# A change to a kernel

A Trainium2 kernel in raw Bass. Each change is traced through the code before it is run; then its result is given, and at the end why.

## The inputs

From the reference program:

~~~python
D_MODEL = 1024
BATCH = 1
SEQ = 512
DEPTH = 2
CHUNK = 128
RET_HEADS = 4
RET_QK_DIM = 128
RET_V_DIM = 256
RET_QK_WIDTH = RET_HEADS * RET_QK_DIM
RET_V_WIDTH = RET_HEADS * RET_V_DIM
GMLP_GROUPS = 4
GMLP_WIDTH = D_MODEL
GMLP_GROUP_DIM = GMLP_WIDTH // GMLP_GROUPS
POOL_WINDOWS = (2, 4, 8, 16)
POOL_GROUPS = 4
POOL_WIDTH = D_MODEL
POOL_GROUP_DIM = POOL_WIDTH // POOL_GROUPS
N_BRANCH = 3
BRANCH_WIDTH = D_MODEL
D_FF = 4 * D_MODEL
N_MOD = 6
ROPE_BASE = 10000.0
EPS = 1e-6
SPLITS = (RET_QK_WIDTH, RET_QK_WIDTH, RET_V_WIDTH, RET_V_WIDTH,
          GMLP_WIDTH, GMLP_WIDTH, POOL_WIDTH, N_BRANCH * D_MODEL)
D_IN = 2 * RET_QK_WIDTH + 2 * RET_V_WIDTH + 2 * GMLP_WIDTH + POOL_WIDTH + N_BRANCH * D_MODEL
N_A_LAYERS = DEPTH // 2
N_B_LAYERS = DEPTH - N_A_LAYERS
A_HEADS = 16
A_HEAD_DIM = D_MODEL // A_HEADS
A_QKV_WIDTH = 3 * A_HEADS * A_HEAD_DIM
Q_BLOCK = 128
B_GROUPS = ((128, 1), (512, 4), (2048, 16))
B_N_GROUPS = len(B_GROUPS)
B_HEADS_PER_GROUP = 8
def setup_inputs(seed=0):
    out = dict(first_inputs(seed))
    for name, value in second_inputs(seed + 1).items():
        if name != "x":
            out[name + "_2"] = value
    return out
def setup_inputs(seed=0):
    import zlib
    import numpy as np
    out = dict(_drawn_inputs(seed))
    spreads = {}
    factors = {'norm1': 4.821,
     'norm2': 3.449,
     'bs_gmlp': 2.72,
     'vnorm_gmlp': 8.0,
     'b_pool': 29.19,
     'kv_norm_g_2': 3.232,
     'ffn_conv_b_2': 2.869}
    for name, (base, spread) in spreads.items():
        noise = np.random.default_rng([zlib.crc32(name.encode()), seed]).standard_normal(out[name].shape)
        drawn = base * np.exp(spread * noise) if base else spread * noise
        out[name] = __import__('jax').numpy.asarray(drawn.astype(out[name].dtype))
    for name, factor in factors.items():
        out[name] = (out[name] * factor).astype(out[name].dtype)
    return out
~~~

## The kernel

This version passes the check below. Parts that the changes do not touch are left out, as marked.

~~~python
from contextlib import ExitStack, contextmanager
import numpy as np
import concourse.bass as bass
from concourse import mybir
F32 = mybir.dt.float32
F32R = mybir.dt.float32r
I32 = mybir.dt.int32
ACT = mybir.ActivationFunctionType
ALU = mybir.AluOpType
AX = mybir.AxisListType
P = 128
S = 512
D = 1024
KT = D // P
# ... lines 15 to 19 left out
SLABS = (8, 8, 6)
EPS = 1e-6
NEG = -1e30
RING = 4
# ... lines 24 to 29 stand in the diff
FIRST_MOD = (8, 0, None, 9, 10, 2, 11, 3, 12, 4, 13, 5, 14, 6, 15, 7)
FIRST_SHIFT = tuple(n for n, m in enumerate(FIRST_MOD) if m is None)
SHIFT_BANK = (3,)
POOL_RESTS = 7
LAYER_TILES = N_ADA + 8 * 8 + 3 * 16 + 4 + 8 * 7
LAYER_BANKS = LAYER_TILES - N_ADA + 4
FFN2_TILES = 2 * sum(SLABS) + 8 * len(SLABS)
TILES = LAYERS * LAYER_TILES + (16 + 8 + 8 + FFN2_TILES) + (12 + 12 + 12 + 4 + FFN2_TILES)
# ... lines 38 to 49 left out
class Count:
    def __init__(self, start=0):
        self.n, self.off = start, None
    def value(self, back=0):
        return self.n - back if self.off is None else self.off + (self.n - back)
    def next(self, k=1):
        self.n += k
        return self.value()
def span(i, n):
    return slice(i, i + n) if isinstance(i, int) else bass.ds(i, n)
def at(i):
    return slice(i, i + 1) if isinstance(i, int) else bass.ds(i, 1)
@contextmanager
def repeat(eng, trips, steps):
    saved = [(c, c.n, c.off, k) for c, k in steps.items()]
    with eng.Fori(0, trips) as i:
        for c, _, off, k in saved:
            c.off = i * k if off is None else off + i * k
        yield i
        for c, n, _, k in saved:
            assert c.n == n + k, f"a pass adds {c.n - n}, not {k}: {[x.n - m for x, m, _, _ in saved]}"
    for c, n, off, k in saved:
        c.n, c.off = n + k * trips, off
def build(nc, stream, first, xT, crow, pos, consts, decay, tables, ws, bs, vec2, wf, outT):
    with ExitStack() as ctx:
        def sb(name, shape, dt=F32):
            return ctx.enter_context(nc.sbuf_tensor(name, shape, dt))
        def sem(name):
            return ctx.enter_context(nc.semaphore(name))
        raw = sb("raw", [P, RING, TILE])
        hi = sb("hi", [P, RING, TILE], F32R)
        lo = sb("lo", [P, RING, TILE], F32R)
        x = sb("x", [P, KT, S])
        with nc.sbuf_tensor("hH", [P, KT, S], F32R) as hH, nc.sbuf_tensor("hL", [P, KT, S], F32R) as hL:
            pass
        hF = sb("hF", [P, 2 * KT * S])
        with nc.sbuf_tensor("yH", [P, KT, S], F32R) as yH, nc.sbuf_tensor("yL", [P, KT, S], F32R) as yL:
            pass
        yF = sb("yF", [P, 2 * KT * S])
        with nc.sbuf_tensor("halved", [P, 3 * KT, S], F32R) as halved:
            pass
        act3 = sb("act3", [P, 3 * KT, S])
        halfB, halfA, halfM = halved[:, KT:2 * KT], halved[:, 0:KT], halved[:, 2 * KT:3 * KT]
        A, B, M = act3[:, 0:KT], act3[:, KT:2 * KT], act3[:, 2 * KT:3 * KT]
        st = sb("st", [P, 4, S])
        with nc.sbuf_tensor("tabR", [P, 4, S], F32R) as tabR:
            pass
        tab = sb("tab", [P, 3072])
        with nc.sbuf_tensor("scrR", [P, 1280], F32R) as scrR:
# ... lines 99 to 103 left out
        mod = sb("mod", [P, N_ADA])
# ... lines 105 to 111 left out
        pb = ctx.enter_context(nc.psum_tensor("pb", [P, 8, S], F32))
# ... lines 113 to 152 left out
        def block_A(p, j):
            at = KT * S + p * S + j * P
# ... lines 155 to 158 left out
        def summed_A(p, hp):
            if p == A_HEADS // 2 - 1:
                return yF[:, (2 + hp) * S:(2 + hp) * S + S - P]
            at = (7 - p % 2 + KT * hp) * S
# ... lines 163 to 182 left out
        def bias_B(hp, half):
            if hp and not half:
                return scr[:, 2 * S:2 * S + 256]
            at = 1152 + 512 * hp + 256 * (half - hp)
# ... lines 187 to 189 left out
        def probs_B(u, hp):
            at = (2 * u + hp) % 4 * S + (P if u == 1 else 0)
            return (tab if u >= 2 else yF)[:, at:at + b_width(u)]
        def summed_B(p, hp):
            at = (4 + 2 * (p % 2) + hp) * S
            return yF[:, at:at + S]
        def out_B(p):
            at = 8 + 2 * (p % 2)
            return yF[:, at * S:(at + 1) * S], yF[:, (at + 1) * S:(at + 2) * S]
        OUTS = [(0, n, 2) for n in range(0, KT, 2)] + [(1, n, 2) for n in range(0, KT - 2, 2)] + [(1, KT - 2, 1), (1, KT - 1, 1)]
        HALF = (slice(0, S // 2), slice(S // 2, S))
        B_PAIRS, B_UNITS = 4, 16
        yBH, yBL = halved[:, 12:16], halved[:, 16:20]
# ... lines 203 to 205 left out
        def first_at(n):
            if n < 8:
                return yF[:, n * TILE:(n + 1) * TILE]
# ... lines 209 to 214 stand in the diff
        r_tok = stat[:, 8:12]
        mcol = sb("mcol", [P, 64])
        negc = sb("negc", [P, 64])
        landed = [sem(f"landed{s}") for s in range(RING)]
        first_in = [sem(f"first_in{n}") for n in range(N_FIRST)]
        shift_full = sem("shift_full")
        hi_ready = sem("hi_ready")
        lo_ready = sem("lo_ready")
        tile_done = sem("tile_done")
        half_full = sem("half_full")
        token_full = sem("token_full")
        bank_free = sem("bank_free")
# ... lines 227 to 260 left out
        rs_full = sem("rs_full")
        summed = sem("summed")
        rooted = sem("rooted")
        h_ready = sem("h_ready")
# ... lines 265 to 270 stand in the diff
        score_ready = sem("score_ready")
        o_full = sem("o_full")
        o_normed = sem("o_normed")
        half_ready = sem("half_ready")
# ... lines 275 to 326 left out
        product = sem("product")
# ... lines 328 to 340 left out
        def _(sp):
# ... lines 342 to 367 left out
            with repeat(sp, (TILES - early) // RING, {freed: RING}) as i:
                for s in range(RING):
                    sp.wait_ge(lo_ready, freed.next())
                    sp.dma_start(raw[:, s], stream[bass.ds(i * RING + (early + s), 1)].rearrange("a p c -> (a p) c")
                                 ).then_inc(landed[s], 16)
            for half, n, size in OUTS:
                c = HALF[half]
                sp.wait_ge(out_ready, KT * half + n + size)
                sp.dma_start(outT[:, n:n + size, c], act3[:, n:n + size, c]).then_inc(out_done, 16)
            sp.wait_ge(out_done, 16 * len(OUTS))
        @block.gpsimd
        def _(pool):
            banks, layers, vecs, sq, osq, osr, lr = Count(4), Count(), Count(), Count(), Count(), Count(), Count()
# ... lines 381 to 404 left out
            def sum_all(double=False, split=False):
# ... lines 406 to 412 left out
                if split:
                    pool.sem_inc(late_added, 1)
                    pool.wait_ge(late_rounded, lr.next())
# ... lines 416 to 421 stand in the diff
                    pool.wait_ge(hi_ready, k + 1)
                    pool.tensor_tensor(lo[:, k], raw[:, k], hi[:, k].bitcast(F32), ALU.subtract)
                    pool.drain().then_inc(lo_ready, 1)
                pool.wait_ge(h_full, k + 1)
                pool.tensor_tensor(hL[:, k], st[:, k % 4], hH[:, k].bitcast(F32), ALU.subtract)
                pool.drain().then_inc(h_pool, 1)
            pool.dma_start(v2[:], vec2).then_inc(vec_in, 16)
            for l in range(LAYERS):
# ... lines 430 to 434 left out
                pool.sem_inc(ws_seen, 1)
                pool.affine_select(out=wsT, in_=wsT, pattern=[[0, 4], [1, P]], compare_op=ALU.is_ge, fill=0.0,
                                   base=0, channel_multiplier=-1).then_inc(ws_ready, 1)
                for h in range(R_HEADS):
# ... lines 439 to 441 left out
                    pool.drain().then_inc(osq_added, 1)
                    pool.wait_ge(osq_rounded, osr.next())
                    pool.tensor_tensor(sqL(h), o[:, 0:S], sqH(h).bitcast(F32), ALU.subtract)
# ... lines 445 to 450 stand in the diff
                    sum_all(double=True)
                banks.next(LAYER_BANKS - 16)
            pool.wait_ge(layer_done, 1 + LAYERS)
# ... lines 454 to 456 left out
            for p in range(A_HEADS // 2):
                for n, (j, hp) in enumerate(A_BLOCKS):
# ... lines 459 to 472 left out
            pool.wait_ge(y_ready, 56 * LAYERS + 8)
# ... lines 474 to 478 left out
            pool.wait_ge(bank_free, banks.next(12))
# ... lines 480 to 493 left out
            for p in range(B_PAIRS):
                if p >= 2:
                    pool.wait_ge(b_total, p - 1)
                for u in (1, 2):
                    for hp in range(2):
                        pool.wait_ge(bT_exp, 2 * (4 * p + u) + hp + 1)
                        total = summed_B(p, hp)
                        if u == 1:
                            first, second = (yF[:, (2 * n + hp) * S:(2 * n + hp + 1) * S] for n in range(2))
                            pool.tensor_tensor(total, first, second, ALU.add)
                        else:
                            natural = total.rearrange("p (b r) -> p b r", r=4)
                            part = probs_B(u, hp).rearrange("p (r b) -> p b r", r=4)
# ... lines 507 to 516 left out
        def _(pe):
            tiles, banks = Count(4), Count()
            h_k, y_k, half_k = Count(), Count(), Count()
# ... lines 520 to 562 left out
            def tiles_T(n, aH, aL, ready, ks=KT, peel=False, ada=False, between={}):
                if peel:
                    first_T(aH, aL, ready, ks, between)
                    n -= RING
                    ready = None
                with repeat(pe, n // RING, {tiles: RING + 4 * ada, banks: RING}):
                    for s in range(RING):
                        tile_T(s, aH, aL, ks, ready if s == 0 else None, ada)
# ... lines 571 to 737 left out
            def last_tiles_halved(aH, aL):
                for s in (2, 3):
                    pe.wait_ge(lo_ready, tiles.next())
                    pe.wait_ge(bank_free, banks.next())
                    half_tile(s, s, aH, aL, HALF[0]).then_inc(half_full, 1)
                half_tile(2, 6, aH, aL, HALF[1], {3: lambda: half_sums(0)}).then_inc(tile_done, 1)
                half_spread(0)
                half_tile(3, 7, aH, aL, HALF[1]).then_inc(tile_done, 1)
# ... lines 746 to 753 left out
            def final_tiles(aH, aL, ks):
                for s in (1, 2, 3):
                    pe.wait_ge(lo_ready, tiles.next())
                    pe.wait_ge(bank_free, banks.next())
                    half_tile(s, s, aH, aL, HALF[0], ks=ks).then_inc(half_full, 1)
                pe.wait_ge(bank_free, banks.value(-1))
                half_tile(1, 0, aH, aL, HALF[1], {3: lambda: final_mean(0)}, ks).then_inc(tile_done, 1)
                half_tile(2, 6, aH, aL, HALF[1], ks=ks).then_inc(tile_done, 1)
                half_tile(3, 7, aH, aL, HALF[1], ks=ks).then_inc(tile_done, 1)
            def first_tiles_halved(h0):
                for half, c in enumerate(HALF):
                    for k in range(KT):
# ... lines 766 to 769 left out
                        w = slice(k * P, (k + 1) * P)
                        pe.wait_ge(h_rounded, rounded.next())
                        for s in range(3):
                            if half == k == 0:
                                pe.wait_ge(lo_ready, tiles.next())
                                pe.wait_ge(bank_free, banks.next())
                            pe.matmul(pb[:, s, c], hi[:, s, w], hH[:, k, c], start=k == 0, stop=False)
                            pe.matmul(pb[:, s, c], lo[:, s, w], hH[:, k, c], start=False, stop=False)
                        pe.wait_ge(h_ready, h0 + KT * half + k + 1)
                        for s in range(3):
                            ins = pe.matmul(pb[:, s, c], hi[:, s, w], hL[:, k, c], start=False, stop=k == KT - 1)
# ... lines 781 to 786 stand in the diff
                                    start=first and t == 0, stop=last and t == TT - 1)
                return ins
            def late_sums():
                pe.wait_ge(sq_sum, ss.next())
# ... lines 791 to 822 left out
            for l in range(LAYERS):
# ... lines 824 to 834 left out
                def scores(h):
                    pe.wait_ge(rope_ready, rope.value() + 8)
                    for j in range(TT):
                        if j == 0 and h:
                            pe.wait_ge(score_ready, sc.value() + 4 * h)
                        if j == 3:
                            pe.wait_ge(score_ready, sc.value() + 4 * h + 1)
# ... lines 842 to 865 left out
                pe.wait_ge(bank_free, banks.value(-4))
# ... lines 867 to 874 left out
                pe.wait_ge(o_normed, on.value() + 2)
                tile_T(0, hH, hL, between={1: lambda: square_sum(2)})
                square_sum(3)
                pe.wait_ge(o_normed, on.value() + 4)
# ... lines 879 to 904 left out
                for g in range(4):
                    pe.wait_ge(lo_ready, tiles.next())
                    pe.wait_ge(bank_free, banks.next(2))
                    pe.wait_ge(half_ready, half_k.next(2))
                    for e in range(2):
                        for k in range(2):
                            w = slice(k * 256 + e * P, k * 256 + (e + 1) * P)
                            ins = three(pb[:, (2 * g + e) % 4], hi[:, g, w], lo[:, g, w],
                                        halfB[:, 2 * g + k], halfA[:, 2 * g + k], k == 0, k == 1)
                    ins.then_inc(tile_done, 1)
                gated_pairs(ada=True)
                y_k.next(8)
                m0 = half_k.value()
# ... lines 918 to 920 left out
                    tile_T(s, halfB, halfM)
                last_tiles_halved(halfB, halfM)
                h0 = h_k.value()
# ... lines 924 to 933 stand in the diff
                    last_tiles_halved(yH, yL)
                else:
                    tiles_T(8, yH, yL, (y_ready, y_k.value()))
                y_k.next(8)
            def conv_ffn(mean_at, last=False):
                h0 = h_k.value()
                h_k.next(8)
                for j, n in enumerate(SLABS):
                    if j == 0:
                        tiles_T(2 * n, yH, yL, (h_ready, h0), peel=True, between={mean_at: late_mean})
                    else:
                        tiles_T(2 * n, yH, yL, None)
                    if last and j == len(SLABS) - 1:
                        first_T(midH, midL, (y_ready, y_k.value()), n)
# ... lines 948 to 1130 left out
            def scores_B(U):
                p, u = U // 4, U % 4
                g, w, at = max(0, u - 1), b_width(u), b_bank(U)
# ... lines 1134 to 1231 left out
        def _(act):
            split, done, stf = Count(), Count(4), Count()
            land = [Count() for _ in range(RING)]
# ... lines 1235 to 1237 left out
            def tick(s, static=None, ada=False):
                s = (s + AHEAD) % RING
                if static is not None and static + AHEAD >= TILES:
                    return
                at_land = land[s].next(16)
                if ada:
                    return
                act.wait_ge(landed[s], at_land)
                act.wait_ge(tile_done, split.next())
                act.activation(hi[:, s], raw[:, s], ACT.Copy).then_inc(hi_ready, 1)
# ... lines 1248 to 1254 left out
            def to_st(s, scale=1.0, bias=0.0, func=ACT.Identity, bank=None):
                act.wait_ge(st_free, stf.next())
                b = s if bank is None else bank
                act.activation(st[:, s:s + 1], pb[:, b:b + 1], func, bias=bias, scale=scale).then_inc(bank_free, 1)
            def tiles_T(n, drain, uses_st=True, last=False, peel=False, ada=False, x_steps={}):
                def body(i, first=False):
                    for s in range(RING):
                        t = None if not last else TILES - RING * (n // RING - i) + s
                        if ada:
                            for j in ADA_TICKS[s]:
                                tick(j, ada=j < RING)
                        elif s or not first:
                            tick(s, t)
                        act.wait_ge(tile_done, done.next())
                        drain(i, s)
                if peel:
                    body(0, True)
                    bodies(n // RING - 1, {**({stf: RING} if uses_st else {}), **x_steps}, lambda i: body(i + 1))
                    return
                bodies(n // RING, {**({stf: RING} if uses_st else {}), **x_steps, **(dict(ada_ring) if ada else {})},
                       body, last)
            tok = Count()
            def token_wait(t):
                if t < TT - 1:
                    act.wait_ge(token_full, tok.next())
                else:
                    act.wait_ge(tile_done, done.next(RING))
# ... lines 1282 to 1290 left out
            def square(k):
                act.activation(act3[:, at(k)], x[:, at(k)], ACT.Square).then_inc(squared, 1)
# ... lines 1293 to 1296 left out
            def to_x_halved(shift, peel=False):
                def square_of(k, c):
                    act.wait_ge(x_added, xa.next())
                    act.activation(A[:, k, c], x[:, k, c], ACT.Square).then_inc(squared, 1)
                def rounded(half, k):
                    c = HALF[half]
                    act.wait_ge(h_scaled, hs.next())
                    act.activation(hH[:, k, c], st[:, k % 4, c], ACT.Identity, bias=shift[:, k:k + 1]).then_inc(h_rounded, 1)
# ... lines 1305 to 1327 left out
                done.next(KT)
            def to_late(dst, gain, double=False, second=None):
                def work(k):
                    act.wait_ge(x_added, xa.next())
                    act.activation(dst[:, k], x[:, k], ACT.Identity, bias=0.0, scale=gain[:, k:k + 1]).then_inc(h_rounded, 1)
                    square(k)
                    if double:
                        act.activation(B[:, k], x[:, k], ACT.Square, scale=v2[:, W_FIN1 + k:W_FIN1 + k + 1]).then_inc(squared, 1)
                    if second is not None:
# ... lines 1337 to 1342 stand in the diff
                act.wait_ge(late_added, la.next())
                act.activation(sumH, A[:, 0], ACT.Copy).then_inc(late_rounded, 1)
                act.wait_ge(summed, sums.next())
                act.activation(rows, pb[:, 5], ACT.Abs_reciprocal_sqrt, bias=epsc, scale=-2.0)
                act.drain()
                act.activation(root_sq, rows, ACT.Square).then_inc(rooted, 1)
            def late_tiles(work, func=ACT.Sqrt):
                act.activation(cs[:, 2, 0:1], epsc, func)
                tick(0)
                for n in range(KT):
                    done.next()
# ... lines 1354 to 1357 left out
            def late_rows(double=False):
# ... lines 1359 to 1364 left out
                act.activation(rows, pb[:, 5], ACT.Copy).then_inc(r_copied, 1)
# ... lines 1366 to 1384 left out
            act.activation(first_rows, first_root, ACT.Square).then_inc(rooted, 1)
            def first_hi(s):
                split.next()
                act.wait_ge(landed[s], land[s].next(16))
                act.activation(hi[:, s], raw[:, s], ACT.Copy).then_inc(hi_ready, 1)
# ... lines 1390 to 1408 left out
                def drain(i, s):
                    to_st(s, func=ACT.Identity if s % 2 else ACT.Sigmoid)
                tiles_T(16, drain, ada=ada)
            of, means, oa = Count(1), Count(), Count()
            for l in range(LAYERS):
                def drain_to(first, func):
                    def drain(i, s):
                        act.activation(act3[:, at(i * RING + s + first), :], pb[:, s:s + 1], func
                                       ).then_inc(bank_free, 1)
                    return drain
                def drain_tok(first, func):
                    def drain(i, t):
                        act.activation(act3[:, bass.ds(i + first + 2 * t, 1), :], pb[:, t:t + 1], func
                                       ).then_inc(bank_free, 1)
                    return drain
                tiles_T(8, lambda i, s: None, uses_st=False, peel=True)
                tiles_N(2, drain_tok(8, ACT.Copy))
# ... lines 1426 to 1432 left out
                def root_of(h):
# ... lines 1434 to 1438 left out
                    act.activation(rr_head(h), r_head(h), ACT.Square).then_inc(rooted, 1)
                def rounded_sum(h):
                    act.wait_ge(osq_added, oa.next())
                    act.activation(sqH(h), Osq[h % 2][:, 0:S], ACT.Copy).then_inc(osq_rounded, 1)
# ... lines 1443 to 1466 left out
                tiles_T(8, drain_to(0, ACT.Gelu_apprx_tanh), uses_st=False, ada=True)
                for n in range(KT):
                    s = n % RING
                    tick(s)
                    act.wait_ge(tile_done, done.next())
                    act.wait_ge(y_ready, l * 56 + (8 + n + 1))
                    act.activation(A[:, n], pb[:, s], ACT.Copy).then_inc(bank_free, 1)
                pairs()
                for g in range(4):
                    tick(g)
                    act.wait_ge(tile_done, done.next())
                    for e in range(2):
                        n = 2 * g + e
                        to_st(n % 4, scale=v1[:, span(l * V_ALL + (V_PS + n), 1)], bias=bpps[:, n:n + 1])
                pairs(True)
# ... lines 1482 to 1490 stand in the diff
                    act.wait_ge(gain_ready, 1)
                    late_tiles(to_late(hH, gain2, double=True))
            cv, us, pr = Count(), Count(), Count()
            def conv_ffn(layer):
                wide_rows()
                first = 0
                for j, n in enumerate(SLABS):
                    def gate(m):
# ... lines 1499 to 1503 left out
                    for i in range(2 * n):
# ... lines 1505 to 1514 left out
                        act.activation(A[:, s], st[:, s], ACT.Identity, scale=w, bias=b).then_inc(c_ready, 1)
                        if i % 2 == 0 and m:
                            act.wait_ge(product, pr.next())
                            act.activation(midH[:, m - 1], A[:, 2 * (m - 1) % RING], ACT.Copy).then_inc(product_hi, 1)
# ... lines 1519 to 1524 left out
            def split_hi(first):
                for n in range(8):
# ... lines 1527 to 1531 left out
                    act.activation(halved[:, first + n], st[:, s], ACT.Copy).then_inc(qk_hi, 1)
            split_hi(0)
            act.wait_ge(f_full, 1)
            act.activation(zT[0:32], pb[0:32, 4], ACT.Copy).then_inc(zT_ready, 1)
# ... lines 1536 to 1679 left out
        def _(dve):
            split, drained = Count(), Count(4)
            land = [Count() for _ in range(RING)]
            lands = lambda n: {c: 16 * n for c in land}
            done = Count(4)
# ... lines 1685 to 1697 left out
            def tick(s, static=None, ada=None, width=TILE):
                s = (s + AHEAD) % RING
                if static is not None and static + AHEAD >= TILES:
                    return
                at_land = land[s].next(16)
                if ada is not None:
                    dve.wait_ge(landed[s], at_land)
                    ada_sum(s, ada)
                    return
                dve.wait_ge(hi_ready, split.next())
                dve.tensor_tensor(lo[:, s, 0:width], raw[:, s, 0:width], hi[:, s, 0:width].bitcast(F32), ALU.subtract
                                  ).then_inc(lo_ready, 1)
# ... lines 1710 to 1720 left out
            def tiles_T(n, work, last=False, peel=False, ada=None, from_bank=False):
                def body(i, first=False):
                    for s in range(RING):
                        t = None if not last else TILES - RING * (n // RING - i) + s
                        if ada is not None:
                            for j in ADA_TICKS[s]:
                                if j >= RING or not first:
                                    tick(j, ada=four[:, j:j + 1] if j < RING else None)
                            if s == 1:
                                take(i, ada)
                        elif s or not first:
                            tick(s, t)
                        done.next()
                        if work is None:
                            drained.next()
                        elif from_bank:
                            drained.next()
                            dve.wait_ge(tile_done, done.value())
                            work(i, s)
                        else:
                            dve.wait_ge(bank_free, drained.next())
                            work(i, s)
                if peel:
                    body(0, True)
                    bodies(n // RING - 1, lambda i: body(i + 1), steps={**ring, **lands(2)} if ada is not None else None)
                    return
                bodies(n // RING, body, last, {**ring, **lands(2)} if ada is not None else None)
# ... lines 1748 to 1824 left out
            def add_halved(gate, gain, shift, peel=False):
# ... lines 1826 to 1828 left out
                def rstd_of(half):
                    a, b = 2 * half, 2 * half + 2
                    newton(pb[:, 4, a:b], stat[:, 8 + a:8 + b], stat[:, 12 + a:12 + b], stat[:, 4 + a:4 + b], 1.0 / D)
                    dve.sem_inc(rs_ready, 1)
# ... lines 1833 to 1836 left out
                def rest(half, k):
                    c = HALF[half]
                    dve.wait_ge(h_rounded, hr.next())
                    dve.scalar_tensor_tensor(hL[:, k, c], st[:, k % 4, c], shift[:, k:k + 1], hH[:, k, c].bitcast(F32),
                                             ALU.add, ALU.subtract).then_inc(h_ready, 1)
                for n in range(KT - 2):
                    if n or not peel:
                        tick(n % RING)
                    dve.wait_ge(tile_done, done.next())
                    add(n, n % RING, slice(0, S)).then_inc(bank_free, 1)
# ... lines 1847 to 1853 left out
                dve.wait_ge(tile_done, done.next())
# ... lines 1855 to 1860 left out
                for k in range(KT):
                    if k == 2:
                        dve.wait_ge(tile_done, done.next())
# ... lines 1864 to 1879 left out
                drained.next(KT)
            def add_to_x(n, last=False, gate=None, final=False, peel=False):
                def add(i, s):
                    k = at(i * RING + s)
                    if gate is None:
                        dve.tensor_tensor(x[:, k], pb[:, s:s + 1], x[:, k], ALU.add).then_inc(bank_free, 1)
                    else:
                        dve.scalar_tensor_tensor(x[:, k], pb[:, s:s + 1], mod[:, at(i * RING + s + gate)], x[:, k],
                                                 ALU.mult, ALU.add).then_inc(bank_free, 1)
                    ins = dve.drain()
# ... lines 1890 to 1895 stand in the diff
            pi2 = 2 * np.pi
            c1 = 6.28125
            c2 = float(np.float32(round((pi2 - c1) * 2 ** 21) / 2 ** 21))
            c3 = float(np.float32(pi2 - c1 - c2))
# ... lines 1900 to 2007 left out
            for l in range(LAYERS):
# ... lines 2009 to 2094 left out
                for n in range(KT):
# ... lines 2096 to 2105 left out
                    drained.next()
# ... lines 2107 to 2125 left out
                for i in range(4):
                    for s in range(RING):
                        tick(s, width=S if i == 3 and s else TILE)
                        done.next()
                        dve.wait_ge(bank_free, drained.next())
# ... lines 2131 to 2133 left out
                for g in range(4):
                    tick(g, width=TILE if g else S)
                    done.next()
                    for e in range(2):
                        n = 2 * g + e
                        dve.wait_ge(bank_free, drained.next())
                        halves(st[:, n % 4], yH[:, n], yL[:, n])
                        dve.sem_inc(st_free, 1)
                def last_branch(i, s):
                    if s % 2:
# ... lines 2144 to 2150 left out
                        dve.tensor_tensor(halfM[:, n], b, halfB[:, n].bitcast(F32), ALU.subtract)
                        dve.drain().then_inc(half_ready, 1)
                        dve.sem_inc(st_free, 2)
                tiles_T(16, last_branch, ada=0)
                tick(0)
                geff_of(l, V_N2, 32)
                add_halved(16, geff, mod[:, 24:32], peel=True)
                def hidden(i, s):
                        n = at(i * RING + s)
                        u = st[:, s:s + 1]
                        dve.scalar_tensor_tensor(u, u, 0.0, u, ALU.max, ALU.mult)
                        dve.drain()
# ... lines 2163 to 2171 stand in the diff
                    dve.sem_inc(layer_done, 1)
                else:
                    dve.wait_ge(vec_in, 16)
                    dve.tensor_tensor(gain2[:], v2[:, W_FIN1:W_FIN1 + 8], v2[:, W_MIX:W_MIX + 8], ALU.mult)
                    dve.drain().then_inc(gain_ready, 1)
                    late_tiles(lambda k: late_rest(k, hH, hL, gain2), gate=40)
                    dve.sem_inc(layer_done, 1)
            gt, cr, ph = Count(), Count(), Count()
            def conv_ffn(layer):
# ... lines 2181 to 2185 left out
                first = 0
                for j, n in enumerate(SLABS):
# ... lines 2188 to 2193 left out
                    for i in range(2 * n):
                        s, m = i % RING, i // 2
                        drained.next()
                        dve.wait_ge(tile_done, done.next())
                        dve.tensor_tensor(st[:, s], pb[:, s], rows, ALU.mult).then_inc(bank_free, 1)
# ... lines 2199 to 2201 left out
                        if i % 2 == 0 and m:
                            multiplied(m - 1)
                            dve.drain().then_inc(product, 1)
                        if i % 2 and m:
# ... lines 2206 to 2208 left out
                            dve.drain().then_inc(y_ready, 1)
# ... lines 2210 to 2503 left out
def kernel(**inputs):
# ... lines 2505 to 2509 left out
    for l in range(LAYERS):
        w = a["w_in"][l]
        q, k, v, g, u, vs, p, gates = np.split(w, np.cumsum([512, 512, 1024, 1024, 1024, 1024, 1024]), axis=1)
        gate = [tiles_t(gates[:, D * n:D * (n + 1)]) for n in range(3)]
# ... lines 2514 to 2523 left out
    def conv_ffn(l):
        up, down, at = tiles_t(a["ffn_w_up_2"][l]), a["ffn_w_down_2"][l], 0
# ... lines 2526 to 2536 left out
    first = np.stack([next(late) if m is None else ada[0][m] for m in FIRST_MOD])
# ... lines 2538 to 2546 left out
    data = {
        "stream": stream, "first": first,
        "xT": np.ascontiguousarray(a["x"][0].T.reshape(KT, P, S).transpose(1, 0, 2)),
        "crow": np.ascontiguousarray(a["c"][0].reshape(1, D)),
        "pos": np.ascontiguousarray(np.broadcast_to(a["positions"], (P, S))),
        "consts": c, "decay": decay, "tables": tables,
# ... lines 2553 to 2563 left out
~~~

## The check

Each version is built for the chip and then run in the instruction-level simulator with its race detector on. The run must end, and the outputs must be finite and agree with the reference within bounds. A version can fail by a data race, a semaphore race, a deadlock, NaN or inf, wrong values, a read of memory that it has not written, or a refusal by the build. The simulator fills memory that was never written with NaN and refuses most reads of bytes that still belong to an earlier tile.

## Change 1, to the kernel above

~~~diff
--- before.py
+++ after.py
@@ -24,6 +24,7 @@
 ADA_TICKS = ((0, 1), (2, 3, 4), (5, 6), (7,))
 AHEAD = RING - 1
 TILE = KT * P
+FAST_SLABS, FAST_GROUPS = (1, 2, 3), 4
 N_ADA = 6 * D // P
 N_FIRST = 16
 FIRST_ON_PE = (1,)
@@ -209,6 +210,16 @@
             return act3[:, KT + 2 * (n - 8):KT + 2 * (n - 8) + 2].rearrange("p a s -> p (a s)")
         wfHL = scrR[:, 2 * S:2 * S + KT * 32].rearrange("p (k n) -> p k n", k=KT)
         midH, midL = halved[:, KT:2 * KT], halved[:, 2 * KT:3 * KT]
+        quarters = lambda a: a.rearrange("p a (b c) -> p (a b) c", b=2)
+        KH, TH = (slice(0, 4), slice(4, KT)), (slice(0, S // 2), slice(S // 2, S))
+        t_raw = [None] + [quarters(act3[:, 10 + 2 * n:12 + 2 * n]) for n in range(1, 5)]
+        t_part = [quarters(act3[:, 20 + 2 * n:22 + 2 * n]) for n in range(2)]
+        tokH = [None, hH[:, KH[0], TH[1]]] + [quarters(halved[:, 4 * n - 8:4 * n - 6]) for n in range(2, 5)]
+        tokL = [None, hL[:, KH[0], TH[1]]] + [quarters(halved[:, 4 * n - 6:4 * n - 4]) for n in range(2, 5)]
+        e_at = lambda q, i=None: slice(12 + 6 * q, 15 + 6 * q) if i is None else 12 + 6 * q + i - 2
+        eH_at = lambda q, i=None: slice(15 + 6 * q, 18 + 6 * q) if i is None else 15 + 6 * q + i - 2
+        kept = lambda q, i: st[:].rearrange("p a s -> p (a s)")[:, (4 * q + i) * 256:(4 * q + i + 1) * 256]
+        fast_at = lambda l, j, g: (l * len(FAST_SLABS) + j - 1) * FAST_GROUPS + g
         gain2 = sb("gain2", [P, 8])
         stat2 = sb("stat2", [P, 16])
         r_first, r_resid = stat2[:, 0:4], stat2[:, 8:12]
@@ -265,6 +276,17 @@
         h_scaled = sem("h_scaled")
         h_rounded = sem("h_rounded")
         x_added = sem("x_added")
+        t_sums = sem("t_sums")
+        t_hi = sem("t_hi")
+        t_lo = sem("t_lo")
+        s1_ready = sem("s1_ready")
+        w_sums = sem("w_sums")
+        e_hi = sem("e_hi")
+        e_lo = sem("e_lo")
+        p_full = sem("p_full")
+        p_kept = sem("p_kept")
+        d_ready = sem("d_ready")
+        hidden_hi = sem("hidden_hi")
         y_ready = sem("y_ready")
         rope_ready = sem("rope_ready")
         score_full = sem("score_full")
@@ -416,6 +438,42 @@
                     pool.tensor_tensor(sumL, A[:, 0], sumH.bitcast(F32), ALU.subtract)
                     pool.drain()
                 pool.sem_inc(sq_sum, 1)
+            def token_sums(l):
+                pool.wait_ge(h_ready, KT - POOL_RESTS + 16 * (2 * l + 1))
+                b = lambda n, k, t: (hH, hL)[n][:, KH[k], TH[t]].bitcast(F32)
+                pool.tensor_tensor(t_raw[1], b(0, 0, 1), b(0, 0, 0), ALU.subtract)
+                pool.tensor_tensor(t_raw[3], b(0, 1, 1), b(0, 0, 1), ALU.subtract)
+                pool.tensor_tensor(t_part[0], b(1, 0, 1), b(1, 0, 0), ALU.subtract)
+                pool.tensor_tensor(t_part[1], b(1, 1, 1), b(1, 0, 1), ALU.subtract)
+                pool.drain()
+                pool.tensor_tensor(t_raw[1], t_raw[1], t_part[0], ALU.add)
+                pool.tensor_tensor(t_raw[3], t_raw[3], t_part[1], ALU.add)
+                pool.drain()
+                pool.tensor_tensor(t_raw[2], b(0, 1, 1), t_raw[1], ALU.subtract)
+                pool.drain()
+                pool.tensor_tensor(t_raw[2], t_raw[2], b(1, 1, 1), ALU.add)
+                pool.drain()
+                pool.tensor_tensor(t_raw[4], b(0, 1, 0), t_raw[2], ALU.subtract)
+                pool.drain()
+                pool.tensor_tensor(t_raw[4], t_raw[4], b(1, 1, 0), ALU.add)
+                pool.drain().then_inc(t_sums, 1)
+            def weight_sums(l, j, g):
+                n, q = (l + 1) * LAYER_TILES - 64 + 16 * j + 2 * g, g % 2
+                s0, s1 = 2 * q, 2 * q + 1
+                a11, a12, a21, a22 = raw[:, s0, 0:S], raw[:, s0, S:2 * S], raw[:, s1, 0:S], raw[:, s1, S:2 * S]
+                e2, e3, e4 = (act3[:, e_at(q, i)] for i in (2, 3, 4))
+                pool.wait_ge(landed[s0], 16 * (n // RING + 1))
+                pool.wait_ge(landed[s1], 16 * (n // RING + 1))
+                if fast_at(l, j, g) >= 2:
+                    pool.wait_ge(p_full, 5 * (fast_at(l, j, g) - 1))
+                pool.tensor_tensor(e3, a11, a21, ALU.subtract)
+                pool.drain()
+                pool.tensor_tensor(a21, a21, a22, ALU.add)
+                pool.drain().then_inc(s1_ready, 1)
+                pool.tensor_tensor(e2, a21, a11, ALU.subtract)
+                pool.drain()
+                pool.tensor_tensor(e4, a12, e2, ALU.subtract)
+                pool.drain().then_inc(w_sums, 1)
             sq.next(KT)
             for k in range(POOL_RESTS):
                 if k < RING:
@@ -445,6 +503,11 @@
                     pool.drain().then_inc(osq_split, 1)
                 banks.next(16)
                 sum_squares()
+                token_sums(l)
+                pool.wait_ge(t_lo, l + 1)
+                for j in FAST_SLABS:
+                    for g in range(FAST_GROUPS):
+                        weight_sums(l, j, g)
                 if l < LAYERS - 1:
                     sum_squares()
                 else:
@@ -781,6 +844,39 @@
                             if half and k == KT - 1:
                                 ins.then_inc(tile_done, 1)
                 tile_T(3, hH, hL)
+            def fast_group(l, j, g):
+                at, q = fast_at(l, j, g), g % 2
+                s0, s1, d0 = 2 * q, 2 * q + 1, 4 + 2 * q
+                one_sum, other_sum = pb[:, s0, 0:256], pb[:, s1, 0:256]
+                quarter = lambda k, t: (hH[:, KH[k], TH[t]], hL[:, KH[k], TH[t]])
+                ring_part = lambda s, k: [w[:, s, k * S:(k + 1) * S] for w in (hi, lo)]
+                extra = lambda i: (halved[:, eH_at(q, i)], halved[:, e_at(q, i)])
+                def product(out, weights, tokens, first=True):
+                    (wH, wL), (aH, aL) = weights, tokens
+                    for k in range(4):
+                        w = slice(k * P, (k + 1) * P)
+                        for n, (wP, aP) in enumerate(((wH, aH), (wH, aL), (wL, aH))):
+                            ins = pe.matmul(out, wP[:, w], aP[:, k], start=first and k == n == 0, stop=k == 3 and n == 2,
+                                            skip_group_check=not first)
+                    return ins
+                pe.wait_ge(lo_ready, tiles.next())
+                pe.wait_ge(bank_free, banks.next(2))
+                product(one_sum, ring_part(s0, 0), quarter(0, 0)).then_inc(p_full, 1)
+                pe.wait_ge(lo_ready, tiles.next())
+                if j == 1 and g == 0:
+                    pe.wait_ge(t_lo, l + 1)
+                product(other_sum, ring_part(s1, 0), (tokH[1], tokL[1])).then_inc(p_full, 1)
+                if g >= 2:
+                    pe.wait_ge(y_ready, y_k.value() + 2 * (g - 1))
+                product(pb[:, d0, 0:256], ring_part(s0, 1), quarter(1, 0)).then_inc(tile_done, 1)
+                product(pb[:, d0 + 1, 0:256], ring_part(s1, 1), (tokH[4], tokL[4])).then_inc(tile_done, 1)
+                pe.wait_ge(e_lo, at + 1)
+                pe.wait_ge(p_kept, 3 * at + 1)
+                product(one_sum, extra(2), (tokH[2], tokL[2]), False).then_inc(p_full, 1)
+                pe.wait_ge(p_kept, 3 * at + 2)
+                product(other_sum, extra(4), quarter(1, 1), False).then_inc(p_full, 1)
+                pe.wait_ge(p_kept, 3 * at + 3)
+                product(one_sum, extra(3), (tokH[3], tokL[3]), False).then_inc(p_full, 1)
             def column_of(n, a, first, last):
                 for t in range(TT):
                     ins = pe.matmul(pb[:, 4, 4 * n + t:4 * n + t + 1], a[:, t * P:(t + 1) * P], ones[:, 0:1],
@@ -924,10 +1020,11 @@
                 h_k.next(16)
                 first_tiles_halved(h0)
                 tiles_T(4, hH, hL, None)
-                with repeat(pe, 3, {tiles: 16, banks: 16, y_k: 8}):
+                for j in FAST_SLABS:
                     tiles_T(8, yH, yL, (y_ready, y_k.value()))
                     y_k.next(8)
-                    tiles_T(8, hH, hL, None)
+                    for g in range(FAST_GROUPS):
+                        fast_group(l, j, g)
                 if l < LAYERS - 1:
                     for n in range(6):
                         tile_T(n % RING, yH, yL, ready=None if n else (y_ready, y_k.value()))
@@ -1337,6 +1434,65 @@
                         act.activation(yH[:, k], x[:, k], ACT.Identity, bias=0.0, scale=second[:, k:k + 1]
                                        ).then_inc(kv_rounded, 1)
                 return work
+            def token_hi(l):
+                act.wait_ge(t_sums, l + 1)
+                for n in (1, 2, 3, 4):
+                    act.activation(tokH[n], t_raw[n], ACT.Copy)
+                act.drain().then_inc(t_hi, 1)
+            def fast_hi(l, j, g, part):
+                at, q = fast_at(l, j, g), g % 2
+                if part == 2:
+                    act.wait_ge(w_sums, at + 1)
+                    act.activation(halved[:, eH_at(q)], act3[:, e_at(q)], ACT.Copy).then_inc(e_hi, 1)
+                    return
+                s = 2 * q + part
+                act.wait_ge(landed[s], land[s].next(16))
+                if part:
+                    act.wait_ge(s1_ready, at + 1)
+                act.wait_ge(tile_done, split.next())
+                act.activation(hi[:, s], raw[:, s], ACT.Copy).then_inc(hi_ready, 1)
+            def down_slab(l, j):
+                for n in range(KT):
+                    if n < 5:
+                        tick(n % RING)
+                    elif n == 6:
+                        for part in range(3):
+                            fast_hi(l, j, 0, part)
+                    act.wait_ge(tile_done, done.next())
+            def fast_slab(l, j):
+                def keep(g, i, bank):
+                    at, q = fast_at(l, j, g), g % 2
+                    act.wait_ge(p_full, 5 * at + i + 1)
+                    act.activation(kept(q, i), pb[:, bank, 0:256], ACT.Copy).then_inc(p_kept, 1)
+                def hidden_out(g, e):
+                    d = pb[:, 4 + 2 * (g % 2) + e]
+                    act.wait_ge(d_ready, 2 * fast_at(l, j, g) + e + 1)
+                    act.activation(d, d, ACT.Relu)
+                    act.drain()
+                    act.activation(d, d, ACT.Square)
+                    act.drain()
+                    act.activation(yH[:, 2 * g + e], d, ACT.Copy).then_inc(hidden_hi, 1)
+                for g in range(FAST_GROUPS):
+                    s0, s1 = 2 * (g % 2), 2 * (g % 2) + 1
+                    if g:
+                        hidden_out(g - 1, 0)
+                        hidden_out(g - 1, 1)
+                    keep(g, 0, s0)
+                    if g + 1 < FAST_GROUPS:
+                        fast_hi(l, j, g + 1, 0)
+                    else:
+                        tick(1)
+                    keep(g, 1, s1)
+                    if g + 1 < FAST_GROUPS:
+                        fast_hi(l, j, g + 1, 1)
+                        fast_hi(l, j, g + 1, 2)
+                    else:
+                        tick(2)
+                    keep(g, 2, s0)
+                    done.next(2)
+                hidden_out(FAST_GROUPS - 1, 0)
+                hidden_out(FAST_GROUPS - 1, 1)
+                tick(3)
             la = Count()
             def wide_rows():
                 tick(0)
@@ -1482,9 +1638,10 @@
                 tick(0)
                 to_x_halved(mod[:, 24:32], peel=True)
                 tiles_T(8, lambda i, s: to_st(s), peel=True)
-                with repeat(act, 3, {split: 16, done: 16, stf: 8, **{c: 64 for c in land}}):
-                    tiles_T(8, lambda i, s: None, uses_st=False)
-                    tiles_T(8, lambda i, s: to_st(s))
+                token_hi(l)
+                for j in FAST_SLABS:
+                    down_slab(l, j)
+                    fast_slab(l, j)
                 if l < LAYERS - 1:
                     to_x_halved(mod[:, 0:8])
                 else:
@@ -1890,6 +2047,68 @@
                     if final:
                         ins.then_inc(x_added, 1)
                 tiles_T(n, add, last=last, peel=peel, from_bank=True)
+            def token_lo(l):
+                dve.wait_ge(t_hi, l + 1)
+                for n in (1, 2, 3, 4):
+                    ins = dve.tensor_tensor(tokL[n], t_raw[n], tokH[n].bitcast(F32), ALU.subtract)
+                ins.then_inc(t_lo, 1)
+            def fast_lo(l, j, g):
+                at, q = fast_at(l, j, g), g % 2
+                for s in (2 * q, 2 * q + 1):
+                    land[s].next(16)
+                    dve.wait_ge(hi_ready, split.next())
+                    if s == 2 * q:
+                        dve.wait_ge(w_sums, at + 1)
+                    dve.tensor_tensor(lo[:, s], raw[:, s], hi[:, s].bitcast(F32), ALU.subtract).then_inc(lo_ready, 1)
+                dve.wait_ge(e_hi, at + 1)
+                dve.tensor_tensor(halved[:, e_at(q)], act3[:, e_at(q)], halved[:, eH_at(q)].bitcast(F32), ALU.subtract
+                                  ).then_inc(e_lo, 1)
+            def down_slab(l, j):
+                for n in range(KT):
+                    if n < 5:
+                        tick(n % RING)
+                    elif n == 6:
+                        fast_lo(l, j, 0)
+                    drained.next()
+                    dve.wait_ge(tile_done, done.next())
+                    dve.scalar_tensor_tensor(x[:, n], pb[:, n % RING], mod[:, 40 + n:41 + n], x[:, n], ALU.mult, ALU.add
+                                             ).then_inc(bank_free, 1)
+            def fast_slab(l, j):
+                def hidden_rest(g, e):
+                    n = 2 * g + e
+                    dve.wait_ge(hidden_hi, 2 * fast_at(l, j, g) + e + 1)
+                    dve.tensor_tensor(yL[:, n], pb[:, 4 + 2 * (g % 2) + e], yH[:, n].bitcast(F32), ALU.subtract
+                                      ).then_inc(y_ready, 1)
+                for g in range(FAST_GROUPS):
+                    at, q = fast_at(l, j, g), g % 2
+                    one_sum, other_sum = pb[:, 2 * q, 0:256], pb[:, 2 * q + 1, 0:256]
+                    d0, d1 = pb[:, 4 + 2 * q], pb[:, 5 + 2 * q]
+                    if g:
+                        hidden_rest(g - 1, 0)
+                        hidden_rest(g - 1, 1)
+                    dve.wait_ge(p_kept, 3 * at + 1)
+                    dve.wait_ge(tile_done, done.next())
+                    dve.tensor_tensor(d0[:, TH[0]], d0[:, TH[0]], kept(q, 0), ALU.add)
+                    dve.wait_ge(tile_done, done.next())
+                    dve.tensor_copy(kept(q, 3), d1[:, TH[0]])
+                    if g + 1 < FAST_GROUPS:
+                        fast_lo(l, j, g + 1)
+                    else:
+                        tick(1)
+                        tick(2)
+                    dve.wait_ge(p_kept, 3 * at + 3)
+                    dve.wait_ge(p_full, 5 * at + 4)
+                    dve.tensor_tensor(d0[:, TH[1]], other_sum, kept(q, 2), ALU.add)
+                    dve.drain().then_inc(d_ready, 1)
+                    dve.wait_ge(p_full, 5 * at + 5)
+                    dve.tensor_tensor(d1[:, TH[0]], one_sum, kept(q, 3), ALU.add)
+                    dve.tensor_tensor(d1[:, TH[1]], one_sum, kept(q, 1), ALU.add)
+                    drained.next(2)
+                    dve.drain().then_inc(d_ready, 1)
+                    dve.sem_inc(bank_free, 2)
+                hidden_rest(FAST_GROUPS - 1, 0)
+                hidden_rest(FAST_GROUPS - 1, 1)
+                tick(3)
             dve.sem_inc(mix_free, 2)
             dve.wait_ge(pos_in, 16)
             dve.wait_ge(setup_in, 16)
@@ -2163,9 +2382,10 @@
                         halves(u, yH[:, n], yL[:, n])
                         dve.sem_inc(st_free, 1)
                 tiles_T(8, hidden, peel=True)
-                with repeat(dve, 3, {split: 16, drained: 16, done: 16, **lands(4)}):
-                    add_to_x(8, gate=40)
-                    tiles_T(8, hidden)
+                token_lo(l)
+                for j in FAST_SLABS:
+                    down_slab(l, j)
+                    fast_slab(l, j)
                 if l < LAYERS - 1:
                     first_vectors(l + 1)
                     add_halved(40, geff, mod[:, 0:8])
~~~

### Trace

1. The diff, hunk by hunk.
- Constants: `FAST_SLABS = (1, 2, 3)`, `FAST_GROUPS = 4`.
- Views: `t_raw`, `t_part` (act3), `tokH`, `tokL` (halved, plus a quarter of hH/hL), `e_at`, `eH_at`, `kept` (st), `fast_at`.
- Eleven new semaphores.
- Pool: `token_sums`, `weight_sums` (rewrites a half of `raw`), and their calls.
- PE: `fast_group` on banks 0-7, replacing the hH `tiles_T(8)` in the loop.
- ACT: `token_hi`, `fast_hi`, `down_slab`, `fast_slab`; loop unrolled.
- DVE: `token_lo`, `fast_lo`, `down_slab`, `fast_slab`; loop unrolled.

2. Layout. One row is 512 fp32. `halved` is freed before `act3` is allocated and both are read as the same 24 rows. `t_raw[1..4]` are rows 12-13, 14-15, 16-17, 18-19, and `t_part` rows 20-23. `tokH[2..4]` are rows 0-1, 4-5, 8-9, and `tokL[2..4]` rows 2-3, 6-7, 10-11. For q=0, e is rows 12-14 and eH 15-17; for q=1, e is 18-20 and eH 21-23. The e rows reuse `t_raw`, and `pool.wait_ge(t_lo, l + 1)` comes before the first `weight_sums`. `kept` takes 8 × 256 = 2048 words, all of `st`. No SBUF is added.

3. Algebra. t1=b12−b11, t3=b22−b12, t2=b22−t1, t4=b21−t2. S1=a21+a22, e2=S1−a11, e3=a11−a21, e4=a12−e2. Kept0=P1=a11·b11, kept1=P5=S1·t1, kept2=U2=P1+e2·t2, and other_sum=P5+e4·b22.
- C11=a12·b21+P1.
- C12=U2+P5+e4·b22.
- C22=U2+e3·t3+P5.
- C21=U2+e3·t3+a22·t4. Winograd has −a22·(t2−b21), which equals a22·t4.
All four are right. `tokH[1]` overwrites b12 only after `t_sums`, and `fast_group` uses quarters (0,0), (1,0), (1,1) only.

4. Tile index. Each layer ends with 7 × 8 tiles: up, then (down, up) three times, then down. For j=1 the up slab starts 40 from the end. The code gives −64+16+2g = −48+2g, which disagrees. The tail check: the constant `8 * 7` may include the `halfB, halfM` output tiles, but the loop and its tail alone are 8 + 3×16 + 8 = 64 tiles. Counted from the end E: up0 starts at −64, down at −56, and up j=1 at −48. The first count missed one slab, and −48 is right. LAYER_TILES = 48+64+48+4+56 = 220, a multiple of 4, so the slot of tile n is 2g mod 4 = s0, provided the layer end falls at 220(l+1). The loads of the `first` tensor and the definition of `early` are in lines left out.

5. Ring ticks per (down, up) pair. ACT `down_slab` ticks n=0..4, giving slots 3,0,1,2,3 for down tiles 3..7. `fast_hi` then covers up tiles 0,1, later 2..7. `tick(1)`, `tick(2)`, `tick(3)` give slots 0,1,2 for the next down tiles 0..2. That is 16 per pair on ACT and on DVE, as before. `tile_done` gains 8 + 4×2 = 16. `bank_free` gains 8 + 4×2 = 16. `y_ready` gains 8 from `hidden_rest`.

6. Deadlock at the seam? The split wait allows hi of tile T after `tile_done` of tile T−4. At n=6 ACT has waited for down tiles 0..5, and up tiles 0,1 need down tiles 4,5, which are done. At g=0, `fast_hi(1,0)` writes up tile 2 and needs down 6. At g=1, `fast_hi(2,0)` writes slot 0 and needs the first `tile_done` of group 0, the a12 product, which is the last reader of slot 0. At g=3, `tick(1)` needs group 2's first `tile_done`. No cycle appears among these waits.

7. `raw` in-place sum. Pool rewrites a21 and signals `s1_ready`; ACT waits for it when part=1. Pool reads a11, a12 and a21 until `w_sums`. DVE waits `w_sums` before the `lo_ready` of s0, and the s1 op follows behind that wait, so the refill DMA is ordered after the Pool reads.

8. e rows. For at≥2, Pool waits `p_full` ≥ 5(at−1), the last product of group at−2, which reads e3. `e_lo` precedes those products, so DVE's accesses are covered too. For at=0,1 of layer 1 the same wait and `t_lo` apply. `token_sums` writes rows 12-23 after `h_ready` reaches both halves. Those depend on the halfB/halfM matmuls having finished through the x additions.

9. PSUM banks 4-7. `d0` of group g≥2 waits `y_ready` ≥ y_k + 2(g−1), which is `hidden_rest(g-2)`. For g=0,1 of j≥2, the down slab waits for the previous 8 `y_ready`. For banks 0-3, `banks.next(2)` waits for down tiles 4,5 at g=0, and for group g−2's `sem_inc(bank_free, 2)` at g≥2. That increment follows a drain that follows `p_kept` 3at+3.

10. ACT against DVE on one bank. ACT's `keep(g, 2, s0)` reads s0. DVE reads s0 only after `p_kept` 3at+3 and `p_full` 5at+5. `other_sum` is read after 5at+4, and PE waited `p_kept` 3at+2 before writing it. `hidden_out` follows `d_ready`, which is raised after a drain. `hidden_rest` follows `hidden_hi`. These are ordered.

11. Same-engine neighbours on DVE. `tensor_copy(kept(q, 3), d1[:, TH[0]])` writes kept3 and reads d1. The drain before the first `d_ready` lies between it and `tensor_tensor(d1[:, TH[0]], one_sum, kept(q, 3))`, which closes both hazards. Each of these ops has one PSUM input, which is legal. Kept3 of g−2 was read before a drain.

12. `kept` overwrite by ACT. `keep(g, 0)` waits for P1 of group g, which waited `bank_free` of g−2, after DVE's reads of `kept(q, ·)`. For the first groups, `st` was last used by `hidden`/`halves`. P1 follows the down slab, which waited 8 `y_ready`, raised inside `halves` (left out). After the slab, `add_halved` writes `st` on DVE, later than its drains.

13. `st_free`. The removed code gave 24 `st_free` increments on DVE and took 24 `stf` on ACT. Both are gone together.

14. yH/yL overwrite. `hidden_out(0,0)` writes `yH[:,0]` after `d_ready`, which follows this group's products up to `extra(4)`. The Trainium skill, page PSUM, states that matmuls complete in program order, so the down slab has finished reading.

15. x accumulation. The old `add` ended with `dve.drain()`; the new `down_slab` has none. `x[:, n]` is written in one slab and read in the next. Drains in `fast_slab` lie between them, and after j=3 as well. Before j=1, `x` was written by `add_halved` with the `hidden` drains after it.

16. `token_hi` writes `hH[:, 0:4, 256:512]`, which PE reads in up0. ACT has waited `tile_done` for all 8 up0 tiles before it. DVE's `token_lo` follows `t_hi`. `tokH[2]` in rows 0-1 overlays the squares in A, and Pool's `sum_squares` precedes `t_sums`. PE's reads of tokH/tokL follow `t_lo`.

17. Accumulating after a read. Banks s0 and s1 get no other `start`, so the written-bits stay set. The Trainium skill, page PSUM, allows a synchronised read in the middle of a group. Precision: the weights and tokens are split hi/lo with fp32 sums, so the extra error is small.

18. `p_full` has one producer, PE. `bank_free` gets only DVE increments within the new region, and the mixing at its start is unchanged.

19. Weighing. No fault was found in counts, ordering or algebra. The riskiest new access is Pool's in-place write of `raw[:, s1, 0:S]` with its later reads against the refill DMA. It is closed by `s1_ready` and `dve.wait_ge(w_sums, at + 1)`. The remaining doubt is the unseen ring offset of step 4. The forecast is a pass.

Verdict before the run: it passes the check (chance of passing: 62 in 100).

### Result

The version passed the check. It also gave the right result on a Trainium2 chip.

## Why change 1 passed

A near version read memory that it had not written, or went out of bounds:

~~~text
RuntimeError: Attempt to read data for sbuf tensor halved (id: 16) accessed memory that's potentially conflicting with
  - act3 (line 77, 
~~~

From that version to this one:

~~~diff
--- before.py
+++ after.py
@@ -284,5 +284,4 @@
         e_hi = sem("e_hi")
         e_lo = sem("e_lo")
-        e_free = sem("e_free")
         p_full = sem("p_full")
         p_kept = sem("p_kept")
@@ -467,5 +466,5 @@
                 pool.wait_ge(landed[s1], 16 * (n // RING + 1))
                 if fast_at(l, j, g) >= 2:
-                    pool.wait_ge(e_free, fast_at(l, j, g) - 1)
+                    pool.wait_ge(p_full, 5 * (fast_at(l, j, g) - 1))
                 pool.tensor_tensor(e3, a11, a21, ALU.subtract)
                 pool.drain()
@@ -879,5 +878,4 @@
                 pe.wait_ge(p_kept, 3 * at + 3)
                 product(one_sum, extra(3), (tokH[3], tokL[3]), False).then_inc(p_full, 1)
-                pe.sem_inc(e_free, 1)
             def column_of(n, a, first, last):
                 for t in range(TT):
~~~

The tightest place is the reuse of the e rows. `act3` and `halved` share 24 rows, so Pool's `e3`, written through `act3[:, e_at(q, i)]`, is row 13 (q=0) or 19 (q=1). The last product of a group reads that same row as its low weights, `halved[:, e_at(q, i)]` in `extra(3)`. Group at reuses the rows of group at−2.

`pool.wait_ge(p_full, 5 * (fast_at(l, j, g) - 1))` keeps this right. Each group raises `p_full` five times, so 5(at−1) is the fifth increment of group at−2, attached to the last matmul of the `extra(3)` product. The Trainium skill, page PSUM, gives the rule: an increment attached to a matmul fires on its completion and matmuls complete in program order, while a sequencer-only instruction waits only for earlier ones to be dispatched.

The near version waited on `e_free`, raised by a standalone `pe.sem_inc(e_free, 1)`. Its count was right, but it could fire with matmuls still pending. Pool then wrote the row under the name `act3`, and a read under the name `halved` was refused, as the message says. The message names no instruction; the reader is likely a matmul of `extra(3)` in group at−2, earliest group 0, whose row 13 Pool rewrites for at=2. On a chip the same order could give wrong weights (not run).

The trace in hindsight. Step 8 decided it with `p_full` ≥ 5(at−1), without noting that the increment sits on the matmul; step 19 ranked the `raw` rewrite above it. Step 4's "7 × 8 tiles" and "starts 40 from the end" are false: 8 × 8 = 64 tiles and −48, as the step itself then found. Step 8's "at=0,1 of layer 1 the same wait" is false: at=0,1 lie in l=0 and skip the wait; l=1 opens at 12, 13, waiting for 55, 60. Steps 4, 6, 12, 15 and 16 rested partly on left-out lines. The result settles the ring offset doubted in step 4.

To carry over. When one engine rewrites a buffer that matmuls read, above all through an aliased tensor name, check that the releasing increment is attached to the last matmul that reads it, to a later matmul or to a drain, or comes from an engine that had waited for such an increment before, and is not a standalone `sem_inc` directly behind the matmul, and recount the awaited value against the increments per group.
